# A change to a kernel

A Trainium2 kernel in raw Bass for eight cores. Each change is traced through the code before it is run; then its result is given, and at the end why.

## The inputs

From the reference program:

~~~python
D_MODEL = 1024
BATCH = 8
SEQ = 4096
DEPTH = 1
RET_HEADS = 8
RET_DK = 128
RET_DV = 256
RET_CHUNK = 128
ROPE_BASE = 10000.0
CONV_CH = D_MODEL
CONV_WIDTH = 31
D_FF = 2816
LN_EPS = 1e-5
QK_W = RET_HEADS * RET_DK
V_W = RET_HEADS * RET_DV
SPLIT_POINTS = tuple(int(p) for p in np.cumsum([QK_W, QK_W, V_W, V_W, CONV_CH, CONV_CH, D_MODEL]))
IN_W = 2 * QK_W + 2 * V_W + 2 * CONV_CH + 2 * D_MODEL
def setup_inputs(seed: int = 0) -> dict:
    key = jax.random.key(seed)
    ks = jax.random.split(key, 24)
    beta = (8.0 * DEPTH) ** -0.25
    L = DEPTH
    def nrm(k, shape, scale):
        return jax.random.normal(k, shape, jnp.float32) * scale
    def gain(k, shape):
        return 1.0 + 0.02 * jax.random.normal(k, shape, jnp.float32)
    return {
        "x": jax.random.normal(ks[0], (BATCH, SEQ, D_MODEL), jnp.float32),
        "ffn1_w_gate": nrm(ks[1], (L, D_MODEL, D_FF), D_MODEL ** -0.5),
        "ffn1_w_up": nrm(ks[2], (L, D_MODEL, D_FF), D_MODEL ** -0.5),
        "ffn1_w_down": nrm(ks[3], (L, D_FF, D_MODEL), beta * D_FF ** -0.5),
        "ln1_g": gain(ks[4], (L, D_MODEL)),
        "ln1_b": nrm(ks[5], (L, D_MODEL), 0.02),
        "w_in": nrm(ks[6], (L, D_MODEL, IN_W), D_MODEL ** -0.5),
        "b_in": nrm(ks[7], (L, IN_W), 0.02),
        "ret_gn_g": gain(ks[8], (L, V_W)),
        "conv_k": nrm(ks[9], (L, CONV_WIDTH, 1, CONV_CH), CONV_WIDTH ** -0.5),
        "conv_b": nrm(ks[10], (L, CONV_CH), 0.02),
        "conv_ln_g": gain(ks[11], (L, CONV_CH)),
        "conv_ln_b": nrm(ks[12], (L, CONV_CH), 0.02),
        "w_ret_o": nrm(ks[13], (L, V_W, D_MODEL), beta * V_W ** -0.5),
        "w_conv_o": nrm(ks[14], (L, CONV_CH, D_MODEL), beta * CONV_CH ** -0.5),
        "w_out": nrm(ks[15], (L, D_MODEL, D_MODEL), beta * D_MODEL ** -0.5),
        "ln2_g": gain(ks[16], (L, D_MODEL)),
        "ln2_b": nrm(ks[17], (L, D_MODEL), 0.02),
        "ffn2_w_gate": nrm(ks[18], (L, D_MODEL, D_FF), D_MODEL ** -0.5),
        "ffn2_w_up": nrm(ks[19], (L, D_MODEL, D_FF), D_MODEL ** -0.5),
        "ffn2_w_down": nrm(ks[20], (L, D_FF, D_MODEL), beta * D_FF ** -0.5),
        "ln3_g": gain(ks[21], (L, D_MODEL)),
        "ln3_b": nrm(ks[22], (L, D_MODEL), 0.02),
    }
~~~

## The kernel

This version passes the check below. Parts that the changes do not touch are left out, as marked.

~~~python
from contextlib import ExitStack
import numpy as np
import concourse.bass as bass
import concourse.mybir as mybir
from concourse.bass_utils import run_bass_kernel_spmd
F32 = mybir.dt.float32
BF16 = mybir.dt.bfloat16
AF = mybir.ActivationFunctionType
ALU = mybir.AluOpType
P = 128
D = 1024
SEQ = 4096
TT = 512
NT = SEQ // TT
DFF = 2816
NFC = DFF // P
H = 8
DV = 256
# ... lines 19 to 26 left out
NR = 3
NSH = 3
UPAD = 32
UW = UPAD + SEQ
SHW = TT + 28
# ... lines 32 to 39 left out
NCV = _c
# ... lines 41 to 54 left out
def _ffn_pieces(wg, wu, wd):
    ps = [np.concatenate([_blk(wg, i * P), _blk(wu, i * P)], 1) for i in range(NFC)]
    dn = np.concatenate([_blk(wd, oc * P) for oc in range(8)], 1)
    return ps + [dn[:, i * PC:(i + 1) * PC] for i in range(11)]
def _build_wall(inp):
# ... lines 60 to 64 left out
    wco, wro, wo = inp["w_conv_o"][0], inp["w_ret_o"][0], inp["w_out"][0]
    ps = _ffn_pieces(inp["ffn1_w_gate"][0], inp["ffn1_w_up"][0], inp["ffn1_w_down"][0])
# ... lines 67 to 81 left out
def _build_consts(inp):
    cv = np.zeros((P, NCV), np.float32)
# ... lines 84 to 125 left out
class Sem:
# ... lines 127 to 130 left out
        self.at = {}
# ... lines 132 to 134 left out
    def up(self, inst, key, by=1):
        self.n += by
        self.at[key] = self.n
        inst.then_inc(self.s, by)
    def __getitem__(self, key):
        return self.at.get(key, 1)
JOB = [("1", 6), ("1", 7)] + [("2", i) for i in range(NT - 2)]
def ln_of(f):
    return ("1" if f[0] == "1" else "3", f[1])
def ln_steps(ln):
    return ([("ls1", ln)] + [("lsub", ln, j) for j in range(4)] + [("ls2", ln)] + [("lmul", ln, j) for j in range(4)]
            + [("lno", ln, kc) for kc in range(8)])
def spread(main, side, first, count):
    out = []
    put = 0
    for i, m in enumerate(main):
        out.append(m)
        upto = len(side) * max(0, min(count, i - first + 1)) // count
# ... lines 153 to 158 stand in the diff
        out.append(("dn", f, oc))
        if oc > 0:
            out.append(("st", ln_of(f), oc - 1))
    return out
def head_steps(t, h):
    if h + 1 < H:
        return [("sc", t, h), ("q", t, h + 1), ("F",), ("ds", t, h), ("k", t, h + 1), ("F",), ("gg", t, h + 1, 0), ("o", t, h),
                ("gg", t, h + 1, 1), ("nm", t, h), ("v", t, h + 1), ("F",), ("rt", t, h), ("F",)]
    return [("sc", t, h), ("F",), ("ds", t, h), ("F",), ("o", t, h), ("nm", t, h), ("F",), ("rt", t, h), ("F",)]
def conv_steps(t, cc):
    out = [("cv", t, cc)]
    if cc + NSH < 8:
        out.append(("ush", t, cc + NSH))
    if cc > 0:
        out.append(("st", ("c", t), cc - 1))
    return out
def heads_with(t, f):
    units = [(16, [("gu", f, fc)]) for fc in range(NFC)]
    units += [(NFC, [("dn", f, oc)] + ([("st", ln_of(f), oc - 1)] if oc else [])) for oc in range(8)]
    out = []
# ... lines 179 to 187 stand in the diff
            if h < 2:
                out += conv_steps(t, conv)
                conv += 1
            due += 10 if h < 2 else 17 if h + 1 < H else 27
# ... lines 192 to 195 left out
        out += tags
    return out
def steps():
# ... lines 199 to 240 stand in the diff
              + [("w", PB[n] + h) for h in range(H) for n in ("qk", "gg", "v")]
              + [("w", PB["mg"] + i) for i in range(8)] + [("w", PB["co"] + i) for i in range(4)]
              + [("w", PB["ro"] + i) for i in range(8)] + [("w", PB["wo"] + i) for i in range(4)]
              + [("w", PB["F2"] + i) for i in range(NFP)])
NCS = 16
def casts_at(step):
    kind = step[0]
    if kind == "gu" and step[1][0] == "1" and step[1][1] < 6:
        t, fc = step[1][1], step[2]
        if t < 3:
            return 1 if t == 2 and fc >= 8 and fc % 4 == 0 else 0
        return 1 if t == 3 else 0
    if kind == "dn" and step[1][0] == "1" and step[1][1] < 6:
        return 1 if step[2] % 2 == 0 else 0
    if kind in ("sc", "ds", "o") and step[1] < 2:
# ... lines 256 to 262 stand in the diff
            + ["xb%d" % i for i in range(3)] + ["w%d" % i for i in range(NS1)] + ["f%d" % i for i in range(NS1)] + ["b%d" % i for i in range(NS1)]
            + ["c%d" % i for i in range(NCS)] + ["us%d" % i for i in range(NSH)] + ["sh%d" % i for i in range(NSH)]
            + ["cw"])}
# ... lines 266 to 271 left out
def slots_of(n):
    slot, count, before = [], [], []
    latest, times = {}, {}
    for g in range(n):
        s = g % NS1 if g < 2 * NFP else (g - 2 * NFP + 6) % NS2
        slot.append(s)
        times[s, g < NFP] = times.get((s, g < NFP), 0) + 1
        count.append(times[s, g < NFP])
        before.append(latest.get(s))
        latest[s] = g
    return slot, count, before
def _emit(sems, dmas, tables, dry):
# ... lines 284 to 295 left out
    udram = nc.dram_tensor("udram", [8, P, UW], BF16).ap()
    hb = nc.dram_tensor("hb", [NT, P, 8, TT], BF16).ap()
    hr = nc.dram_tensor("hr", [NT, P, 8, TT], F32).ap()
    hb2 = nc.dram_tensor("hb2", [NT, P, 8, TT], BF16).ap()
    hr2 = nc.dram_tensor("hr2", [NT, P, 8, TT], F32).ap()
    freed, bank_of, use_of = tables["freed"], tables["bank_of"], tables["use_of"]
    done_at, first_at, order = tables["done_at"], tables["first_at"], tables["order"]
    seq = steps()
# ... lines 304 to 306 left out
    with es:
        def sb(name, shape, dt):
            return es.enter_context(nc.sbuf_tensor(name, shape, dt))
        cv = sb("cv", [P, NCV], F32)
        ident = sb("ident", [P, P], BF16)
        ones = sb("ones", [P, P], BF16)
        bvb = sb("bvb", [1, 2048], BF16)
        mask = sb("mskb", [P, P], F32)
        mean = sb("mean", [P, TT], F32)
        var = sb("var", [P, TT], F32)
# ... lines 317 to 332 stand in the diff
            if dt == BF16:
                v = v.bitcast(BF16)
            return v.rearrange("p (a b) -> p a b", b=b)
        ring = at(0, 12288, BF16, PC)
        sgate = at(8192, 4096)
        xb = [at(12288 + 2048 * j, 2048) for j in range(3)]
        xbf, xbf2 = xb[0], xb[1]
# ... lines 340 to 345 stand in the diff
        act3 = [at(28672 + 5632 * j, 5632) for j in range(3)]
        merged = at(28672, 2048)
        sh = at(34304, 3240, BF16, 4 * SHW)
        ust = at(37544, 768)
        qk = at(38312, 1024)
        vbf = at(39336, 1024, BF16, DV)
        rtok = at(40360, 512, BF16, DV)
        tmp = at(40872, 2048, F32)
        scb = at(42920, 256, BF16, P)
        kzb = at(43176, 256, BF16, P)
        Sbf = at(43432, 512, BF16, DV)
        T = at(43944, 768, F32, DV)
        Zst = at(44712, 2048, F32, DV)
# ... lines 359 to 365 stand in the diff
        d_xb = [dmas["xb%d" % i] for i in range(3)]
        d_w = [dmas["w%d" % i] for i in range(NS1)]
        d_f = [dmas["f%d" % i] for i in range(NS1)]
        d_b = [dmas["b%d" % i] for i in range(NS1)]
        d_c = [dmas["c%d" % i] for i in range(NCS)]
        d_us = [dmas["us%d" % i] for i in range(NSH)]
        d_sh = [dmas["sh%d" % i] for i in range(NSH)]
        d_cw = dmas["cw"]
        def cvc(name, i=0):
            return cv[:, CV[name] + i:CV[name] + i + 1]
        def bank(name):
            return ps[:, bank_of.get(name, 0), :]
        def bank16(name):
            return ps[:, bank_of.get(name, 0), :].bitcast(BF16)
        def phase1(f):
            return f[0] == "1" and f[1] < 6
        def resid(f):
            kind, t = f
            if kind == "2":
                return res
            if kind == "c":
                return acc
            if kind == "3":
                return res if t == 7 else acc
            return (acc, res)[t % 2] if t < 6 else acc
        def ffn_resid(f):
            return resid(ln_of(f))
# ... lines 393 to 402 stand in the diff
                uses = [0]
                held = {}
                now = [0]
                def take(name):
                    u = uses[0]
                    uses[0] += 1
                    if dry:
                        order.append(name)
                        bank_of[name] = u % NB
                    if u >= NB:
                        by, value = freed.get(order[u - NB], (s_aev, 1))
                        e.wait_ge(by.s, value)
                    return u % NB
                def piece(inst, i):
                    if (inst, i) not in held:
                        g = len(held)
                        held[inst, i] = g
                        if dry:
                            first_at.setdefault(now[0], []).append(g)
# ... lines 422 to 440 left out
                def gu(f, fc):
                    inst, base, src, _ = ffn_of(f)
                    if fc == 0 and phase1(f):
                        e.wait_ge(d_xb[f[1] % 3].s, 16 * (f[1] // 3 + 1))
                    elif fc == 0 and f[0] == "1":
                        e.wait_ge(d_xc.s, d_xc[f])
                    elif fc == 0:
                        e.wait_ge(d_x2.s, d_x2[f])
                    g = piece(inst, base + fc)
                    dense(("g", f, fc), wv(g, 0, 8, P), src)
                    dense(("u", f, fc), wv(g, 1024, 8, P), src)
                    used(g, ("u", f, fc))
                def dn(f, oc):
                    inst, base, _, act = ffn_of(f)
                    if oc == 0:
                        e.wait_ge(s_un.s, s_un[f, NFC - 1])
                    name = ("d", f, oc)
                    b = take(name)
                    for fc in range(NFC):
                        i, r = divmod(oc * NFC + fc, 16)
                        g = piece(inst, base + NFC + i)
                        mm = e.matmul(ps[:, b, :], lhsT=ring[:, slot_of[g], r * P:(r + 1) * P], rhs=act[:, fc, :],
# ... lines 463 to 478 stand in the diff
                    g = piece(t, PB["glu"] + cc)
                    dense(("ga", t, cc), wv(g, 0, 8, P), xbf)
                    dense(("gb", t, cc), wv(g, 1024, 8, P), xbf)
                    used(g, ("gb", t, cc))
                def conv(t, cc):
                    n = 8 * t + cc
                    e.wait_ge(d_sh[n % NSH].s, 64 * (n // NSH + 1))
                    if cc == 0:
                        e.wait_ge(d_cw.s, 32 * (t + 1))
                    taps = cw[:, cc, :] if cc < 7 else cw7[:, 0, :]
                    b = take(("cv", t, cc))
                    v = sh[:, n % NSH, :].rearrange("p (g w) -> p g w", w=SHW)
                    for m in range(8):
                        for g in range(4):
                            o = (g * 8 + m) * 32
                            inst = e.matmul(ps[32 * g:32 * g + 32, b, :], lhsT=taps[:, o:o + 32], rhs=v[:, g, 4 * m:4 * m + TT],
                                            start=(m == 0), stop=(m == 7))
                    s_grp.up(inst, ("cv", t, cc))
# ... lines 497 to 520 left out
                def scores(t, h):
                    q, k = 2 * (h % 2), 2 * (h % 2) + 1
                    e.wait_ge(s_qadd.s, s_qadd[t, h])
                    e.wait_ge(s_kadd.s, s_kadd[t, h])
# ... lines 525 to 534 left out
                def dstate(t, h):
                    e.wait_ge(s_kzb.s, s_kzb[t, h])
                    e.wait_ge(s_aev.s, s_aev["v", t, h, 1])
# ... lines 538 to 558 left out
                def rtrans(t, h):
                    b = take(("rt", t, h))
                    for c in range(4):
                        e.wait_ge(s_aev.s, s_aev["o", t, h, c])
# ... lines 563 to 571 left out
                def co(t, oc):
                    g = piece(t, PB["co"] + oc // 2)
                    if oc == 0:
                        e.wait_ge(s_lno.s, s_lno[("c", t), 7])
# ... lines 576 to 583 left out
                def wo(t, oc):
                    if oc == 1:
                        return
                    if oc > 1:
                        g = piece(t, PB["wo"] + oc // 2)
                        dense(("wo", t, oc), wv(g, 1024 * (oc % 2), 8, P), merged)
                        used(g, ("wo", t, oc))
                        return
                    g = piece(t, PB["wo"])
                    b = [take(("wo", t, 0)), take(("wo", t, 1))]
                    e.wait_ge(s_mrg.s, s_mrg[t, 6])
                    for j in range(2):
                        w = wv(g, 1024 * j, 8, P)
                        for k in range(7):
                            e.matmul(ps[:, b[j], :], lhsT=w[:, k, :], rhs=merged[:, k, :], start=(k == 0), stop=False)
                    e.wait_ge(s_mrg.s, s_mrg[t, 7])
                    for j in range(2):
                        w = wv(g, 1024 * j, 8, P)
                        s_grp.up(e.matmul(ps[:, b[j], :], lhsT=w[:, 7, :], rhs=merged[:, 7, :], start=False, stop=True), ("wo", t, j))
                    used(g, ("wo", t, 1))
                e.wait_ge(s_init.s, s_init["ones"])
                for i, step in enumerate(seq):
                    now[0] = i
                    kind, a = step[0], step[1:]
                    if kind == "gu":
# ... lines 609 to 616 stand in the diff
                        conv(*a)
                    elif kind in ("q", "k"):
                        qk_proj(*a, "qk".index(kind))
                    elif kind == "gg":
# ... lines 621 to 623 left out
                    elif kind == "sc":
                        scores(*a)
                    elif kind == "ds":
# ... lines 627 to 631 left out
                    elif kind == "gt":
# ... lines 633 to 637 left out
                    elif kind == "wo":
                        wo(*a)
            @block.scalar
            def _(e):
                def evac(name, out, in_, func, **kw):
                    e.wait_ge(s_grp.s, s_grp[name])
# ... lines 644 to 653 stand in the diff
                    name = ("g", f, fc)
                    evac(name, sgt[:, n % NSG, :], bank(name), AF.Silu)
                def dn(f, oc):
                    e.wait_ge(s_dev.s, s_dev["d", f, oc])
                    square(ln_of(f), ffn_resid(f)[:, oc, :], oc)
                def ls1(ln):
                    e.wait_ge(s_stat.s, s_stat[ln, 7])
                    if ln_no[ln] > 0:
                        e.wait_ge(s_mul.s, s_mul[lns[ln_no[ln] - 1], 3])
                    s_msq.up(e.activation(out=msq[:], in_=ps[:, 6, :], func=AF.Square, scale=1.0 / D), ln)
                    s_mean.up(e.activation(out=mean[:], in_=ps[:, 6, :], func=AF.Copy, scale=1.0 / D), ln)
                def ls2(ln):
                    e.wait_ge(s_var.s, s_var[ln])
                    s_std.up(e.activation(out=var[:], in_=var[:], func=AF.Sqrt, bias=cvc("eps")), ln)
                def lno(ln, kc):
                    kind, t = ln
                    src = resid(ln)[:, kc, :]
                    if kind == "3":
                        return
                    e.wait_ge(s_mul.s, s_mul[ln, kc // 2])
                    if kind == "1" and t >= 6:
                        if kc == 0:
                            e.wait_ge(s_grp.s, s_grp["u", ln, NFC - 1])
                        s_lno.up(e.activation(out=xbf2[:, kc, :], in_=src, func=AF.Identity, bias=cvc("ln1_b", kc),
                                              scale=cvc("ln1_g", kc)), (ln, kc))
                        if kc == 7:
                            e.wait_ge(s_lno.s, s_lno[ln, 7])
# ... lines 681 to 684 left out
                    if kc == 0 and kind == "2":
                        e.wait_ge(s_grp.s, s_grp["co", t, 7])
# ... lines 687 to 692 left out
                    if kc == 7:
                        e.wait_ge(s_lno.s, s_lno[ln, 7])
                        d_hb.up(e.dma_start(out=(hb if kind == "1" else hb2)[t], in_=usbf[:]), ln, 16)
                def glu(t, cc):
                    if cc >= 2:
                        e.wait_ge(s_dev.s, s_dev["gb", t, cc - 2])
# ... lines 699 to 704 left out
                def conv(t, cc):
                    if cc == 0:
                        e.wait_ge(d_sa.s, d_sa[("1", 4) if t == 0 else ln_of(JOB[t - 1])])
                    name = ("cv", t, cc)
                    evac(name, acc[:, cc, :], bank(name), AF.Identity, bias=cvc("conv_b", cc), scale=0.5)
                    e.wait_ge(s_aev.s, s_aev[name])
                    square(("c", t), acc[:, cc, :], cc)
# ... lines 712 to 719 left out
                def scores(t, h):
                    if (t, h) == (0, 0):
                        e.wait_ge(s_init.s, s_init["z"])
                    else:
                        e.wait_ge(s_grp.s, s_grp[("o", t, h - 1, 1) if h else ("o", t - 1, 7, 1)])
# ... lines 725 to 728 left out
                    e.wait_ge(s_grp.s, s_grp[name])
# ... lines 730 to 734 left out
                def norm(t, h):
                    e.wait_ge(s_nmr.s, s_nmr[t, h])
                    if (t, h) != (0, 0):
                        e.wait_ge(s_grp.s, s_grp[("rt", t, h - 1) if h else ("rt", t - 1, 7)])
# ... lines 739 to 742 left out
                def gates(t, oc):
                    if oc >= 2:
                        e.wait_ge(s_mrg.s, s_mrg[t, oc - 2])
                    elif oc == 0:
                        e.wait_ge(s_qadd.s, s_qadd[t, 7])
                        e.wait_ge(s_kadd.s, s_kadd[t, 7])
# ... lines 749 to 752 left out
                def wo(t, oc):
                    e.wait_ge(s_dev.s, s_dev["wo", t, oc])
# ... lines 755 to 758 left out
                for step in seq:
# ... lines 760 to 771 left out
                    elif kind == "glu":
                        glu(*a)
                    elif kind == "cv":
                        conv(*a)
# ... lines 776 to 779 left out
                    elif kind == "sc":
                        scores(*a)
                    elif kind == "ds":
# ... lines 783 to 785 left out
                    elif kind == "gt":
                        gates(*a)
                    elif kind == "wo":
                        wo(*a)
                e.wait_ge(d_hb.s, d_hb.n)
                e.wait_ge(d_hx.s, d_hx.n)
            @block.vector
            def _(e):
# ... lines 794 to 804 stand in the diff
                    e.wait_ge(s_aev.s, s_aev["g", f, fc])
                    e.wait_ge(s_grp.s, s_grp[name])
                    s_un.up(e.scalar_tensor_tensor(out=act[:, fc, :], in0=sgt[:, n % NSG, :], scalar=0.5, in1=bank(name),
                                                   op0=ALU.mult, op1=ALU.mult), (f, fc))
# ... lines 809 to 815 stand in the diff
                    elif oc == 0:
                        by = d_la if R is acc else d_ls
                        e.wait_ge(by.s, by[f])
                    e.wait_ge(s_grp.s, s_grp[name])
                    if f[0] == "1":
                        done(e.scalar_tensor_tensor(out=R[:, oc, :], in0=R[:, oc, :], scalar=ALPHA, in1=bank(name),
# ... lines 822 to 829 stand in the diff
                    if ln_no[ln] > 0:
                        e.wait_ge(s_rstd.s, s_rstd[lns[ln_no[ln] - 1]])
                    s_var.up(e.scalar_tensor_tensor(out=var[:], in0=ps[:, 7, :], scalar=1.0 / D, in1=msq[:],
                                                    op0=ALU.mult, op1=ALU.subtract), ln)
                def lsub(ln, j):
                    v = resid(ln)[:, 2 * j:2 * j + 2, :]
# ... lines 836 to 841 stand in the diff
                    s_rstd.up(e.reciprocal(out=rstd[:], in_=var[:]), ln)
                def lmul(ln, j):
                    v = resid(ln)[:, 2 * j:2 * j + 2, :]
                    e.wait_ge(s_rstd.s, s_rstd[ln])
                    e.wait_ge(s_sub.s, s_sub[ln, j])
                    s_mul.up(e.tensor_tensor(out=v, in0=v, in1=rstd[:].unsqueeze(1).to_broadcast([P, 2, TT]), op=ALU.mult), (ln, j))
                def glu(t, cc):
                    n = 8 * t + cc
                    name = ("gb", t, cc)
                    e.wait_ge(s_aev.s, s_aev[name])
                    if n >= NSH:
# ... lines 853 to 861 stand in the diff
                    ta, tb = 2 * n, 2 * n + 1
                    if h == 0 and n == 0:
                        e.wait_ge(d_cst.s, 16 * (t + 1))
                        e.wait_ge(s_dev.s, s_dev["gb", t, 7])
                    e.wait_ge(s_grp.s, s_grp[name])
                    pv = bank(name)
                    if h > 0:
                        e.wait_ge((s_qadd, s_kadd)[n].s, (s_qadd, s_kadd)[n][t, h - 1])
                    e.scalar_tensor_tensor(out=tmp[:, ta, :], in0=pv, scalar=cvc(bn, h), in1=cst[:, 0, :], op0=ALU.add, op1=ALU.mult)
                    e.scalar_tensor_tensor(out=tmp[0:64, tb, :], in0=pv[64:128, :], scalar=cv[0:64, CV[bp] + h:CV[bp] + h + 1],
                                           in1=cst[0:64, 1, :], op0=ALU.add, op1=ALU.mult)
                    done(e.scalar_tensor_tensor(out=tmp[64:128, tb, :], in0=pv[0:64, :], scalar=cv[64:128, CV[bp] + h:CV[bp] + h + 1],
                                                in1=cst[64:128, 1, :], op0=ALU.add, op1=ALU.mult), name)
                def scores(t, h):
                    name = ("sc", t, h)
                    if (t, h) == (0, 0):
                        e.wait_ge(d_mask.s, 16)
                    e.wait_ge(s_grp.s, s_grp[name])
                    s_scb.up(e.tensor_tensor(out=scb[:], in0=bank(name).rearrange("p (c i) -> p c i", i=P),
                                             in1=mask[:].unsqueeze(1).to_broadcast([P, 4, P]), op=ALU.mult), (t, h))
                    freed[name] = (s_scb, s_scb.n)
                def dstate(t, h):
                    if (t, h) == (0, 0):
                        e.wait_ge(s_init.s, s_init["z"])
                    else:
                        e.wait_ge(s_sbf.s, s_sbf[(t, h - 1) if h else (t - 1, 7)])
                    for c in range(4):
                        name = ("ds", t, h, c // 2)
                        if c % 2 == 0:
                            e.wait_ge(s_grp.s, s_grp[name])
# ... lines 892 to 900 left out
                def outp(t, h):
                    for c in range(4):
                        name = ("o", t, h, c // 2)
                        if c % 2 == 0:
                            e.wait_ge(s_grp.s, s_grp[name])
# ... lines 906 to 911 left out
                def norm(t, h):
                    e.wait_ge(s_rs.s, s_rs[t, h])
                    s_nmr.up(e.scalar_tensor_tensor(out=nmr[:], in0=mv[:, :, 0], scalar=-1.0, in1=rs[:], op0=ALU.mult, op1=ALU.mult), (t, h))
                def rgate(t, h):
                    name = ("rt", t, h)
                    e.wait_ge(s_grp.s, s_grp[name])
                    for eb in range(2):
                        ec = 2 * h + eb
                        e.wait_ge(s_aev.s, s_aev["gg", t, h, eb])
                        s_gate.up(e.scalar_tensor_tensor(out=sgate[:, ec, :], in0=bank16(name)[:, eb * TT:(eb + 1) * TT],
                                                         scalar=cvc("gn_g", ec), in1=sgate[:, ec, :], op0=ALU.mult, op1=ALU.mult), (t, ec))
                    freed[name] = (s_gate, s_gate.n)
                def merge(kind, t, oc):
                    name = (kind, t, oc)
                    i = 2 * (oc % 2) + (1 if kind == "co" else 0)
                    e.wait_ge(s_aev.s, s_aev["gc" if kind == "co" else "gr", t, oc])
                    e.wait_ge(s_grp.s, s_grp[name])
                    done(e.scalar_tensor_tensor(out=tmp[:, i, :], in0=tmp[:, i, :], scalar=1.0, in1=bank(name),
                                                op0=ALU.add, op1=ALU.mult), name)
                def wo(t, oc):
                    name = ("wo", t, oc)
                    if oc == 0:
                        e.wait_ge(d_ls.s, d_ls["h", t])
# ... lines 935 to 942 stand in the diff
                for step in seq:
                    kind, a = step[0], step[1:]
                    if kind == "gu":
                        gu(*a, n)
# ... lines 947 to 953 left out
                    elif kind == "ls2":
                        ls2(*a)
                    elif kind == "lmul":
# ... lines 957 to 964 stand in the diff
                        scores(*a)
                    elif kind == "ds":
                        dstate(*a)
# ... lines 968 to 975 left out
                    elif kind == "wo":
                        wo(*a)
            @block.gpsimd
            def _(e):
# ... lines 980 to 987 left out
                def load_f1(g):
                    prior = before_of[g]
                    if prior is not None:
                        e.wait_ge(s_grp.s, s_grp[use_of[prior]])
                        e.wait_ge(d_b[slot_of[g]].s, 16 * count_of[prior])
                    d_f[slot_of[g]].up(e.dma_start(out=ring[:, slot_of[g], :], in_=wall[PB["F1"] + g]), g, 16)
                def rope(t, h, n):
                    name = ("qk"[n], t, h)
                    e.wait_ge(s_dev.s, s_dev[name])
                    inst = e.tensor_tensor(out=qk[:, 2 * (h % 2) + n, :], in0=tmp[:, 2 * n, :], in1=tmp[:, 2 * n + 1, :], op=ALU.add)
                    (s_qadd if n == 0 else s_kadd).up(inst, (t, h))
                def outp(t, h):
                    e.wait_ge(s_ve.s, s_ve[t, h])
                    if (t, h) != (0, 0):
                        e.wait_ge(s_aev.s, s_aev[("o", t, h - 1, 3) if h else ("o", t - 1, 7, 3)])
                    s_rs.up(e.tensor_tensor(out=rs[:], in0=ve[:], in1=half[:], op=ALU.pow), (t, h))
                def merge(t, oc):
                    i = 2 * (oc % 2)
# ... lines 1006 to 1011 stand in the diff
                        return
                    R = resid(ln)
                    if kind == "3":
                        e.wait_ge(s_mul.s, s_mul[ln, kc // 2])
                        g, b = "ln3_g", "ln3_b"
                    else:
                        e.wait_ge(s_lno.s, s_lno[ln, kc])
                        g, b = ("A_g1", "A_b1") if kind == "1" else ("A_g2", "A_b2")
                    s_lnf.up(e.tensor_scalar(out=R[:, kc, :], in0=R[:, kc, :], scalar1=cvc(g, kc), scalar2=cvc(b, kc),
                                             op0=ALU.mult, op1=ALU.add), (ln, kc))
                    if kc == 7 and ln != ("2", 7):
                        e.wait_ge(s_lnf.s, s_lnf[ln, 7])
                        to = {"1": hr, "2": hr2, "3": outT}[kind]
                        (d_sa if R is acc else d_ss).up(e.dma_start(out=to[t], in_=R[:]), ln, 16)
# ... lines 1026 to 1030 left out
                load_f1(2)
                s_init.up(e.memset(identf, 0.0), "i0")
                e.wait_ge(s_init.s, s_init["i0"])
                s_init.up(e.affine_select(out=identf, in_=identf, pattern=[[-1, P]], compare_op=ALU.not_equal,
# ... lines 1035 to 1041 stand in the diff
                e.wait_ge(d_cv.s, 16)
                e.tensor_scalar(out=cv[:, CV["A"]:CV["A"] + 32], in0=cv[:, CV["ln1_g"]:CV["ln1_g"] + 32],
                                scalar1=ALPHA, scalar2=None, op0=ALU.mult)
                s_cva.up(e.tensor_scalar(out=cv[:, CV["Y"]:CV["Y"] + 24], in0=cv[:, CV["bb"]:CV["bb"] + 24],
                                         scalar1=0.5, scalar2=None, op0=ALU.mult), "all")
                e.wait_ge(s_cva.s, s_cva["all"])
                for g in range(3, NS1):
# ... lines 1049 to 1055 stand in the diff
                    for g in sorted(done_at):
                        if done_at[g] == i and g + NS1 < NFP:
                            load_f1(g + NS1)
                    if kind == "gu":
                        f, fc = a
                        if fc == NFC - 1 and f[0] == "1" and f[1] < 3:
                            e.wait_ge(s_grp.s, s_grp["u", f, fc])
                            d_xb[f[1]].up(e.dma_start(out=xb[f[1]][:], in_=xT[f[1] + 3]), 1, 16)
                    elif kind in ("q", "k"):
                        rope(*a, "qk".index(kind))
                    elif kind == "o":
# ... lines 1067 to 1072 stand in the diff
                        e.wait_ge(s_grp.s, s_grp["u", ("1", 5), NFC - 1])
                        d_xc.up(e.dma_start(out=xbf2[:], in_=xT[6]), ("1", 6), 16)
                    if kind == "wo" and a == (0, 2):
                        e.wait_ge(d_hx.s, d_hx["1", 6])
# ... lines 1077 to 1082 stand in the diff
                            if kind == "gu":
                                e.wait_ge(s_grp.s, s_grp["g", a[0], a[1]])
                            elif kind == "dn":
                                e.wait_ge(s_grp.s, s_grp["d", a[0], a[1]])
# ... lines 1087 to 1092 left out
            def _(e):
                def load(g):
                    i = tables["nth"][g]
                    prior = before_of[g]
                    e.wait_ge(s_grp.s, s_grp[use_of[prior]])
                    if prior < NFP:
                        e.wait_ge(d_b[slot_of[prior]].s, 16 * count_of[prior])
# ... lines 1100 to 1109 left out
                def load_cw(t):
                    e.wait_ge(s_grp.s, s_grp["d", JOB[t - 1] if t else ("1", 5), 7])
# ... lines 1112 to 1117 left out
                def store_u(t, cc):
                    n = 8 * t + cc
                    e.wait_ge(s_dev.s, s_dev["gb", t, cc])
                    d_us[n % NSH].up(e.dma_start(out=udram[cc, :, UPAD + t * TT:UPAD + (t + 1) * TT], in_=ust[:, n % NSH, :]), n, 16)
                def load_sh(t, cc):
                    n = 8 * t + cc
                    if n >= NSH:
                        e.wait_ge(s_grp.s, s_grp["cv", (n - NSH) // 8, (n - NSH) % 8])
                    if n == 0:
                        e.wait_ge(d_uz.s, 128)
                    e.wait_ge(d_us[n % NSH].s, 16 * (n // NSH + 1))
                    for s in range(4):
                        src = udram[cc, :, t * TT + 1 + s:t * TT + 1 + s + SHW].rearrange("(g c) w -> c g w", c=32)
# ... lines 1131 to 1134 left out
                def load_job(t):
# ... lines 1136 to 1138 left out
                    prior = JOB[t - 1] if t <= NT else ("2", 6)
                    e.wait_ge(s_grp.s, s_grp["u", prior, NFC - 1])
# ... lines 1141 to 1144 left out
                for i, step in enumerate(seq):
# ... lines 1146 to 1149 left out
                    for g in range(nloads):
                        prior = before_of[g]
                        if g >= NFP and prior is not None and done_at.get(prior) == i:
                            load(g)
                    if kind == "gu":
                        f, fc = a
                        if f in (("1", 0), ("1", 1)) and fc == 14:
                            e.wait_ge(s_grp.s, s_grp["g", f, fc])
# ... lines 1158 to 1162 left out
                    elif kind == "dn":
# ... lines 1164 to 1172 left out
                        if f == ("1", 3) and oc == 0:
                            e.wait_ge(s_grp.s, s_grp["u", ("1", 5), NFC - 1])
# ... lines 1175 to 1185 left out
                    elif kind == "sc":
                        t, h = a
                        if h == 5:
                            f = JOB[t]
                            e.wait_ge(s_lno.s, s_lno[("c", t), 7])
# ... lines 1191 to 1200 left out
                        if h == 7 and t + 1 < NT:
                            e.wait_ge(s_dev.s, s_dev["k", t, 7])
                            d_cst.up(e.dma_start(out=cst[:], in_=csd[t + 1]), t + 1, 16)
                    elif kind == "gt":
# ... lines 1205 to 1207 left out
                        if oc == 7 and t + 1 < NT:
                            e.wait_ge(s_grp.s, s_grp["gc", t, 7])
# ... lines 1210 to 1221 left out
def _prep_inputs(inputs):
    inp = {k: np.asarray(v) for k, v in inputs.items()}
    wall = _build_wall(inp)
    cv, bv, cs, mask, cw = _build_consts(inp)
# ... lines 1226 to 1231 left out
def kernel(**inputs):
    in_maps = _prep_inputs(inputs)
    nc = build_program()
    res = run_bass_kernel_spmd(nc, in_maps, core_ids=list(range(len(in_maps))))
# ... lines 1236 to 1240 left out
~~~

## The check

Each version is built for the chip and then run in the instruction-level simulator with its race detector on. The run must end, and the outputs must be finite and agree with the reference within bounds. A version can fail by a data race, a semaphore race, a deadlock, NaN or inf, wrong values, a read of memory that it has not written, or a refusal by the build. The simulator fills memory that was never written with NaN and refuses most reads of bytes that still belong to an earlier tile.

## Change 1, to the kernel above

~~~diff
--- before.py
+++ after.py
@@ -153,6 +153,9 @@
         out += side[put:upto]
         put = upto
     return out + side[put:]
+def after(main, ln):
+    main = [main[0], ("st", ln, 7), main[1], ("ss", ln)] + main[2:]
+    return main, ln_steps(ln)
 def down_steps(f):
     out = []
     for oc in range(8):
@@ -179,9 +182,11 @@
     given, due = 0, 0.0
     conv = 0
     for h in range(H):
-        if h == 2:
-            out.append(("st", ("c", t), 7))
         for s in head_steps(t, h):
+            if h == 2 and s[0] == "sc":
+                out.append(("st", ("c", t), 7))
+            if h == 2 and s[0] == "ds":
+                out.append(("ss", ("c", t)))
             if s[0] != "F":
                 out.append(s)
                 continue
@@ -199,42 +204,43 @@
     seq = []
     for p in range(2):
         tiles = range(3 * p, 3 * p + 3)
-        main = [("gu", ("1", t), fc) for fc in range(NFC) for t in tiles]
+        main, side = [("gu", ("1", t), fc) for fc in range(NFC) for t in tiles], []
         if p:
-            main.insert(1, ("st", ("1", 2), 7))
-        seq += spread(main, ln_steps(("1", 2)) if p else [], 1, 9)
+            main, side = after(main, ("1", 2))
+        seq += spread(main, side, 3, 9)
         for t in tiles:
-            main = down_steps(("1", t))
+            main, side = down_steps(("1", t)), []
             if t > 3 * p:
-                main.insert(1, ("st", ("1", t - 1), 7))
-            seq += spread(main, ln_steps(("1", t - 1)) if t > 3 * p else [], 1, 8)
+                main, side = after(main, ("1", t - 1))
+            seq += spread(main, side, 3, 8)
     for t in range(NT):
         prior = ("1", 5) if t == 0 else ("2", t - 1)
-        main = [("glu", t, 0), ("st", prior, 7)]
-        for cc in range(1, 8):
+        main = []
+        for cc in range(8):
             main.append(("glu", t, cc))
-            if cc <= NSH:
+            if 1 <= cc <= NSH:
                 main.append(("ush", t, cc - 1))
         main += [("q", t, 0), ("k", t, 0), ("gg", t, 0, 0), ("gg", t, 0, 1), ("v", t, 0)]
-        seq += spread(main, ln_steps(prior), 1, 12)
+        main, side = after(main, prior)
+        seq += spread(main, side, 3, 12)
         main = heads_with(t, JOB[t])
-        seq += spread(main, ln_steps(("c", t)), main.index(("sc", t, 2)), 40)
-        main = [("gt", t, 0), ("st", ln_of(JOB[t]), 7)]
+        seq += spread(main, ln_steps(("c", t)), main.index(("ss", ("c", t))), 38)
+        main = [("gt", t, 0)]
         for oc in range(8):
             if oc + 1 < 8:
                 main.append(("gt", t, oc + 1))
             main += [("co", t, oc), ("ro", t, oc)]
-        seq += spread(main, ln_steps(ln_of(JOB[t])), 1, 14)
+        main, side = after(main, ln_of(JOB[t]))
+        seq += spread(main, side, 3, 14)
         for oc in range(8):
             seq.append(("wo", t, oc))
             if oc > 0:
                 seq.append(("st", ("2", t), oc - 1))
     for f, prior in ((("2", 6), ("2", 7)), (("2", 7), ("3", 6))):
-        main = [("gu", f, fc) for fc in range(NFC)]
-        main.insert(1, ("st", prior, 7))
-        seq += spread(main, ln_steps(prior), 1, 8)
+        main, side = after([("gu", f, fc) for fc in range(NFC)], prior)
+        seq += spread(main, side, 3, 8)
         seq += down_steps(f)
-    seq.append(("st", ("3", 7), 7))
+    seq += [("st", ("3", 7), 7), ("ss", ("3", 7))]
     seq += ln_steps(("3", 7))
     return seq
 CAST_ORDER = ([("w", PB["glu"] + i) for i in range(8)] + [("c", 0), ("c", 1)]
@@ -256,7 +262,7 @@
         return 1
     return 0
 def build_program():
-    names = ("grp aev dev stat ybf ysq mean msq var std rstd sub mul lno lnf qadd kadd scb kzb st sz sbf bn ve mvs rs nmr gate mrg "
+    names = ("grp aev dev stat yad ysq sqa mean msq var std rstd sub mul lno lnf qadd kadd scb kzb st sz sbf bn ve mvs rs nmr gate mrg "
              "init cva un").split()
     sems = {n: Sem("s_" + n) for n in names}
     dmas = {n: Sem("d_" + n) for n in (["cv", "mask", "bv", "uz", "hb", "hx", "la", "ls", "sa", "ss", "xt", "x2", "xc", "cst"]
@@ -317,16 +323,17 @@
         rstd = sb("rstd", [P, TT], F32)
         msq = rstd
         identf = rstd[:, 0:P]
-        ybf = sb("ybf", [P, NR, TT], BF16)
-        ysq = sb("ysq", [P, NR, TT], BF16)
+        ysq = sb("ysq", [P, 2, TT], BF16)
+        ysum = sb("ysum", [P, TT], F32)
+        qsum = sb("qsum", [P, TT], F32)
+        ysb = sb("ysb", [P, TT], BF16)
+        qsb = ysq[:, 0, :]
         sgt = sb("sgt", [P, NSG, TT], F32)
-        st6 = sb("st6", [P, 4, 6], F32)
         mv = sb("mv", [P, 4, 2], F32)
         ve = sb("ve", [P, 4], F32)
         rs = sb("rs", [P, 4], F32)
         nmr = sb("nmr", [P, 4], F32)
         half = sb("half", [P, 4], F32)
-        zcol = sb("zcol", [P, UPAD], BF16)
         U = sb("U", [P, 46760], F32)
         def at(o, n, dt=BF16, b=TT):
             v = U[:, o:o + n]
@@ -340,6 +347,8 @@
         cst = at(16384, 1024, F32)
         cw = at(30720, 3584, BF16, 1024)
         cw7 = at(17408, 512, BF16, 1024)
+        st6 = at(17920, 24, F32, 6)
+        zcol = at(46700, 16, BF16, UPAD)[:, 0, :]
         res = at(18432, 4096, F32)
         acc = at(22528, 4096, F32)
         usbf = at(26624, 2048)
@@ -359,7 +368,7 @@
         ps = es.enter_context(nc.psum_tensor("ps", [P, 8, TT], F32))
         for s in (*sems.values(), *dmas.values()):
             s.begin(nc, es)
-        (s_grp, s_aev, s_dev, s_stat, s_ybf, s_ysq, s_mean, s_msq, s_var, s_std, s_rstd, s_sub, s_mul, s_lno, s_lnf, s_qadd, s_kadd,
+        (s_grp, s_aev, s_dev, s_stat, s_yad, s_ysq, s_sqa, s_mean, s_msq, s_var, s_std, s_rstd, s_sub, s_mul, s_lno, s_lnf, s_qadd, s_kadd,
          s_scb, s_kzb, s_st, s_sz, s_sbf, s_bn, s_ve, s_mvs, s_rs, s_nmr, s_gate, s_mrg, s_init, s_cva, s_un) = sems.values()
         d_cv, d_mask, d_bv, d_uz, d_hb, d_hx, d_la, d_ls, d_sa, d_ss, d_xt, d_x2, d_xc, d_cst = (
             dmas[n] for n in ("cv", "mask", "bv", "uz", "hb", "hx", "la", "ls", "sa", "ss", "xt", "x2", "xc", "cst"))
@@ -393,10 +402,8 @@
         lns = [s[1] for s in seq if s[0] == "ls1"]
         ln_no = {ln: i for i, ln in enumerate(lns)}
         cast_no = {w: i for i, w in enumerate(CAST_ORDER)}
-        def ring_no(ln, kc):
-            return 8 * ln_no[ln] + kc
-        def chunk(n):
-            return lns[n // 8], n % 8
+        def prior_of(ln):
+            return lns[ln_no[ln] - 1] if ln_no[ln] else None
         with nc.Block() as block:
             @block.tensor
             def _(e):
@@ -463,16 +470,15 @@
                                       start=(fc == 0), stop=(fc == NFC - 1))
                         used(g, name)
                     s_grp.up(mm, name)
-                def st(ln, kc):
-                    n = ring_no(ln, kc)
-                    if kc == 0 and ln_no[ln] > 0:
-                        prior = lns[ln_no[ln] - 1]
+                def sums(ln):
+                    prior = prior_of(ln)
+                    if prior is not None:
                         e.wait_ge(s_mean.s, s_mean[prior])
                         e.wait_ge(s_var.s, s_var[prior])
-                    e.wait_ge(s_ybf.s, s_ybf[ln, kc])
-                    e.matmul(ps[:, 6, :], lhsT=ones[:], rhs=ybf[:, n % NR, :], start=(kc == 0), stop=(kc == 7))
-                    e.wait_ge(s_ysq.s, s_ysq[ln, kc])
-                    s_stat.up(e.matmul(ps[:, 7, :], lhsT=ones[:], rhs=ysq[:, n % NR, :], start=(kc == 0), stop=(kc == 7)), (ln, kc))
+                    e.wait_ge(s_yad.s, s_yad[ln, 7])
+                    e.matmul(ps[:, 6, :], lhsT=ones[:], rhs=ysb[:], start=True, stop=True)
+                    e.wait_ge(s_sqa.s, s_sqa[ln, 7])
+                    s_stat.up(e.matmul(ps[:, 7, :], lhsT=ones[:], rhs=qsb, start=True, stop=True), (ln, 7))
                 def glu(t, cc):
                     if cc == 0:
                         e.wait_ge(d_xt.s, d_xt[t])
@@ -609,8 +615,8 @@
                         gu(*a)
                     elif kind == "dn":
                         dn(*a)
-                    elif kind == "st":
-                        st(*a)
+                    elif kind == "ss":
+                        sums(*a)
                     elif kind == "glu":
                         glu(*a)
                     elif kind == "cv":
@@ -644,10 +650,11 @@
                     s_aev.up(e.activation(out=out, in_=in_, func=func, **kw), name)
                     freed[name] = (s_aev, s_aev.n)
                 def square(ln, src, kc):
-                    n = ring_no(ln, kc)
-                    if n >= NR:
-                        e.wait_ge(s_stat.s, s_stat[chunk(n - NR)])
-                    s_ysq.up(e.activation(out=ysq[:, n % NR, :], in_=src, func=AF.Square), (ln, kc))
+                    if kc >= 2:
+                        e.wait_ge(s_sqa.s, s_sqa[ln, max(kc - 2, 1)])
+                    elif kc == 0 and prior_of(ln) is not None:
+                        e.wait_ge(s_stat.s, s_stat[prior_of(ln), 7])
+                    s_ysq.up(e.activation(out=ysq[:, kc % 2, :], in_=src, func=AF.Square), (ln, kc))
                 def gu(f, fc, n):
                     if n >= NSG:
                         e.wait_ge(s_un.s, n - NSG + 1)
@@ -794,11 +801,17 @@
                 def done(inst, name):
                     s_dev.up(inst, name)
                     freed[name] = (s_dev, s_dev.n)
-                def ycast(ln, src, kc):
-                    n = ring_no(ln, kc)
-                    if n >= NR:
-                        e.wait_ge(s_stat.s, s_stat[chunk(n - NR)])
-                    s_ybf.up(e.tensor_copy(out=ybf[:, n % NR, :], in_=src), (ln, kc))
+                def sqadd(ln, kc):
+                    if kc == 0:
+                        return
+                    prior = prior_of(ln)
+                    e.wait_ge(s_ysq.s, s_ysq[ln, kc])
+                    if kc > 1:
+                        e.wait_ge(s_sqa.s, s_sqa[ln, kc - 1])
+                    elif prior is not None:
+                        e.wait_ge(s_sqa.s, s_sqa[prior, 7])
+                    s_sqa.up(e.tensor_tensor(out=qsb if kc == 7 else qsum[:], in0=ysq[:, 0, :] if kc == 1 else qsum[:],
+                                             in1=ysq[:, kc % 2, :], op=ALU.add), (ln, kc))
                 def gu(f, fc, n):
                     name = ("u", f, fc)
                     act = act3[f[1] % 3 if phase1(f) else 0]
@@ -809,7 +822,6 @@
                     freed[name] = (s_un, s_un.n)
                 def dn(f, oc):
                     name = ("d", f, oc)
-                    ln = ln_of(f)
                     R = ffn_resid(f)
                     if oc == 0 and f == ("2", 7):
                         e.wait_ge(s_lnf.s, s_lnf[("2", 7), 7])
@@ -822,8 +834,6 @@
                                                     op0=ALU.mult, op1=ALU.add), name)
                     else:
                         done(e.tensor_tensor(out=R[:, oc, :], in0=R[:, oc, :], in1=bank(name), op=ALU.add), name)
-                    e.wait_ge(s_dev.s, s_dev[name])
-                    ycast(ln, R[:, oc, :], oc)
                 def ls1(ln):
                     e.wait_ge(s_stat.s, s_stat[ln, 7])
                     e.wait_ge(s_msq.s, s_msq[ln])
@@ -836,6 +846,7 @@
                     if j == 0:
                         e.wait_ge(s_mean.s, s_mean[ln])
                         e.wait_ge(s_ysq.s, s_ysq[ln, 7])
+                        e.wait_ge(s_yad.s, s_yad[ln, 7])
                     s_sub.up(e.tensor_tensor(out=v, in0=v, in1=mean[:].unsqueeze(1).to_broadcast([P, 2, TT]), op=ALU.subtract), (ln, j))
                 def ls2(ln):
                     e.wait_ge(s_std.s, s_std[ln])
@@ -853,9 +864,6 @@
                         e.wait_ge(d_us[n % NSH].s, 16 * (n // NSH))
                     s_dev.up(e.scalar_tensor_tensor(out=ust[:, n % NSH, :], in0=tmp[:, 2 * (cc % 2) + 1, :], scalar=1.0,
                                                     in1=tmp[:, 2 * (cc % 2), :], op0=ALU.add, op1=ALU.mult), name)
-                def conv(t, cc):
-                    e.wait_ge(s_aev.s, s_aev["cv", t, cc])
-                    ycast(("c", t), acc[:, cc, :], cc)
                 def rope(t, h, n):
                     name = ("qk"[n], t, h)
                     bn, bp = (("bq", "bqp"), ("bk", "bkp"))[n]
@@ -935,8 +943,6 @@
                     e.wait_ge(s_grp.s, s_grp[name])
                     done(e.scalar_tensor_tensor(out=res[:, oc, :], in0=bank(name), scalar=0.5, in1=res[:, oc, :],
                                                 op0=ALU.mult, op1=ALU.add), name)
-                    e.wait_ge(s_dev.s, s_dev[name])
-                    ycast(("2", t), res[:, oc, :], oc)
                 e.wait_ge(d_cv.s, 16)
                 e.wait_ge(s_cva.s, s_cva["all"])
                 n = 0
@@ -957,8 +963,8 @@
                         lmul(*a)
                     elif kind == "glu":
                         glu(*a)
-                    elif kind == "cv":
-                        conv(*a)
+                    elif kind == "st":
+                        sqadd(*a)
                     elif kind in ("q", "k"):
                         rope(*a, "qk".index(kind))
                     elif kind == "sc":
@@ -1006,6 +1012,26 @@
                     e.wait_ge(s_dev.s, s_dev["ro", t, oc])
                     e.wait_ge(s_dev.s, s_dev["co", t, oc])
                     s_mrg.up(e.tensor_tensor(out=merged[:, oc, :], in0=tmp[:, i, :], in1=tmp[:, i + 1, :], op=ALU.add), (t, oc))
+                def yadd(ln, kc):
+                    if kc == 0:
+                        return
+                    kind, t = ln
+                    prior = prior_of(ln)
+                    R = resid(ln)
+                    if kind == "c":
+                        e.wait_ge(s_aev.s, s_aev["cv", t, kc])
+                    elif kind == "2":
+                        e.wait_ge(s_dev.s, s_dev["wo", t, kc])
+                    else:
+                        e.wait_ge(s_dev.s, s_dev["d", ("1" if kind == "1" else "2", t), kc])
+                    if kc > 1:
+                        e.wait_ge(s_yad.s, s_yad[ln, kc - 1])
+                    elif prior is not None:
+                        e.wait_ge(s_yad.s, s_yad[prior, 7])
+                    if kc == 7 and prior is not None:
+                        e.wait_ge(s_stat.s, s_stat[prior, 7])
+                    s_yad.up(e.tensor_tensor(out=ysb[:] if kc == 7 else ysum[:], in0=R[:, 0, :] if kc == 1 else ysum[:],
+                                             in1=R[:, kc, :], op=ALU.add), (ln, kc))
                 def lno(ln, kc):
                     kind, t = ln
                     if kind == "c":
@@ -1035,7 +1061,7 @@
                                           fill=1.0, base=0, channel_multiplier=1), "i1")
                 e.wait_ge(s_init.s, s_init["i1"])
                 e.tensor_copy(out=ident[:], in_=identf)
-                s_init.up(e.memset(zcol[:], 0.0), "zcol")
+                s_init.up(e.memset(zcol, 0.0), "zcol")
                 s_init.up(e.memset(half[:], -0.5), "half")
                 e.memset(cv[:, CV["eps"]:CV["eps"] + 1], EPS)
                 s_init.up(e.memset(ones[:], 1.0), "ones")
@@ -1049,7 +1075,7 @@
                     load_f1(g)
                 d_bv.up(e.dma_start(out=bvb[:], in_=bvrow), 0, 16)
                 for cc in range(8):
-                    d_uz.up(e.dma_start(out=udram[cc, :, 0:UPAD], in_=zcol[:]), cc, 16)
+                    d_uz.up(e.dma_start(out=udram[cc, :, 0:UPAD], in_=zcol), cc, 16)
                 k = 0
                 for i, step in enumerate(seq):
                     kind, a = step[0], step[1:]
@@ -1067,6 +1093,8 @@
                         outp(*a)
                     elif kind == "ro":
                         merge(*a)
+                    elif kind == "st":
+                        yadd(*a)
                     elif kind == "lno":
                         lno(*a)
                     if kind == "dn" and a == (("1", 3), 0):
@@ -1077,6 +1105,7 @@
                         d_xc.up(e.dma_start(out=xbf2[:], in_=xT[7]), ("1", 7), 16)
                     if kind == "glu" and a == (0, 0):
                         e.wait_ge(s_grp.s, s_grp["d", ("1", 5), 7])
+                        e.wait_ge(d_uz.s, 128)
                         s_init.up(e.memset(Zst[:], 0.0), "z")
                     for _ in range(casts_at(step)):
                         if k < len(CAST_ORDER):
~~~

### Trace

1. Hunks in order.
- `after()` puts `("st", ln, 7)` behind main[0] and `("ss", ln)` behind main[1], and returns the `ln_steps` side list.
- `heads_with` places `st 7` before `sc` and `ss` before `ds` of head 2.
- `steps()` moves the side list's start to index 3 (counts 8, 9, 12, 14), and 38 for the conv norm.
- Semaphores: `ybf` is replaced by `yad`, and `sqa` is added.
- SBUF: `ybf` goes, `ysq` shrinks to 2 slots, `ysum`, `qsum`, `ysb` are added, `qsb` aliases `ysq[:, 0, :]`, `st6` and `zcol` move into `U`.
- PE: `st` becomes `sums`, one matmul each to PSUM banks 6 and 7.
- ACT: `square` has new waits on `s_sqa` and `s_stat`.
- Vector: `ycast` goes, `sqadd` arrives, `lsub` also waits on `s_yad`.
- GpSimd: `yadd` is added, and a `d_uz` wait before the `Zst` memset.

2. Names. The string runs "grp aev dev stat yad ysq sqa mean msq var", and the tuple unpacks `s_stat, s_yad, s_ysq, s_sqa, s_mean, s_msq, s_var`. The orders agree. `s_sqa[ln, 0]` and `s_yad[ln, 0]` never exist; `max(kc - 2, 1)` and `if kc > 1` never ask for them.

3. `ysq` slots. `sqadd(1)` reads slots 0 and 1; `square(2)` and `square(3)` both wait for `sqa[ln, 1]`. `square(4)` waits for `sqa 2`, `square(7)` for `sqa 5`, each the last reader of its slot. `sqadd(7)` writes `qsb` (slot 0) after `sqa 6`, whose instruction read slot 0. The next norm's `square(0)` waits for `s_stat[prior, 7]`, raised by the matmul that reads `qsb`. The data are properly guarded, provided that these waits can be met.

4. `ysum`, `qsum`, `ysb`. `yadd` waits for its own previous sum, for `s_yad[prior, 7]` at kc 1, and for `s_stat[prior, 7]` before overwriting `ysb`. `lsub` rewrites R in place only after `s_ysq[ln, 7]` and `s_yad[ln, 7]`. The removed `s_dev` wait in front of `ycast` is replaced through these, since both producers waited for the write of R. All operands are SBUF, so GpSimd is legal here.

5. Moved buffers. `zcol` at 46700..46716 lies in `Zst` (44712..46760). The memset of `Zst` now waits for `d_uz` at 128 = 8 x 16, so the DMA reads are over. `st6` at 17920..17944 lies in `xb[2]` behind `cw7`, which ends at 17920; its first write follows PE matmuls later than the last reader of `xb[2]`. Shapes: 24/6 gives [P, 4, 6] and 32 bf16 give [P, 32]. SBUF growth is 1024 - 160 = 864 bytes; `NCV` and `NSG` are not printed, so no total is possible.

6. Can the new ACT waits form a cycle? `square(ln, kc)` at step `dn kc` now needs `sqadd(max(kc - 2, 1))`. For kc = 2 that is `sqadd(1)`, which runs on Vector at step `("st", ln, 1)`. `down_steps` emits dn0, dn1, st0, dn2, st1, so this step stands behind dn2: a forward wait. It matters what lies between dn2 and st1.

7. Take tile 1 of phase 0, f = ("1", 1), with ln0 = ("1", 0) and ln1 = ("1", 1). After `after()`, main is: 0 dn0, 1 st(ln0, 7), 2 dn1, 3 ss(ln0), 4 st(ln1, 0), 5 dn2, 6 st(ln1, 1), 7 dn3. The side list has 18 entries: 0 `ls1`, 1..4 `lsub`, 5 `ls2`, 6..9 `lmul`, 10..17 `lno`.

`spread(main, side, 3, 8)` gives upto = 18*(i-2)//8: i=3 gives 2, i=4 gives 4, i=5 gives 54//8 = 6. After dn2 it therefore emits side[4:6], that is `lsub 3` and `ls2` of ln0. The order is dn2, lsub(ln0, 3), ls2(ln0), st(ln1, 1).

8. Each engine over that stretch:
- ACT at dn2: `e.wait_ge(s_dev.s, s_dev["d", f, oc])`, then `square(ln1, ., 2)`, which runs `e.wait_ge(s_sqa.s, s_sqa[ln, max(kc - 2, 1)])`, the key (ln1, 1). ln0 gave 7 increments (kc 1..7), so the value wanted is 8. ACT's `ls2(ln0)`, which raises `s_std`, stands behind this.
- Vector after dn2: `lsub 3` passes. Then `ls2(ln0)` runs `e.wait_ge(s_std.s, s_std[ln])`, value 1. `sqadd(ln1, 1)`, the only source of the eighth `s_sqa`, stands behind this.

ACT waits for Vector's `sqadd`, Vector waits for ACT's `Sqrt`. Could either count be met otherwise? `s_std` rises only in ACT's `ls2`, and ln0 is the first norm, so it is 0. `s_sqa` rises only in `sqadd`, and is 7. Raw Bass keeps each engine's written order, and the Trainium skill's architecture overview says that every engine has its own instruction stream and synchronizes only through semaphores, so nothing can jump ahead.

9. Is the point reached? `square(ln1, 0)` at dn0 waits for `s_stat[ln0, 7]`, also a forward wait: PE needs dn1 and then `ss`, with `sqadd(ln0, 7)` behind Vector's dn0 and `yadd(ln0, 7)` on GpSimd. None of these need ACT beyond tile 0, so that one clears. `ls1` follows `ss`, and `square(1)` has no wait. PE runs dn2, Vector adds it, and both engines arrive at the cycle. Lines 809 to 815 are partly unprinted, but they could only stop the run sooner.

10. Other places. In `wo`, dn of the heads and conv, `st 1` follows its chunk's step with no `ls2` between, so the forward wait clears. Tiles 2, 4 and 5 of the down projection repeat the same order. PSUM banks 6 and 7 are guarded by `s_mean[prior]` and `s_var[prior]`.

11. Weighing: the data ordering holds, and rounding the eight-chunk sums to bf16 looks harmless. The cycle between `square(ln1, 2)` on ACT and `ls2(ln0)` on Vector depends on no timing and comes early, in the second tile's down projection. Forecast: the run should stop there with ACT and Vector waiting on each other.

Verdict before the run: it deadlocks (chance of passing: 3 in 100).

### Result

The version deadlocked.

~~~text
DeadlockException: Deadlock detected!
simulate(): machine quiescent with 5 timeline(s) still parked — deadlock:
  Core 0: ACT waits for DVE, DVE waits for ACT.
  Core 0: ACT is stuck at I-25066 (EventSemaphore, just before kernel.py:657): s_sqa (Sem106) is 7 and must be >= 8. DVE I-29629 (TensorTensor, kernel.py:813) would add 1, but comes 4 instructions after I-29625, where DVE is stuck; 216 more instructions would add to it.
  Core 0: DVE is stuck at I-29625 (EventSemaphore, just before kernel.py:853): s_std (Sem110) is 0 and must be >= 1. ACT I-25069 (Activation, kernel.py:674) would add 1, but comes 3 instructions after I-25066, where ACT is stuck; 31 more instructions would add to it.
  Core 0: PL is stuck at I-35978 (EventSemaphore, just before kernel.py:1046): s_lno (Sem114) is 0 and must be >= 1. ACT I-25074 (Activation, kernel.py:699) would add 1, but comes 8 instructions after I-25066, where ACT is stuck; 191 more instructions would add to it.
  Core 0: PE is stuck at I-1663 (EventSemaphore, just before kernel.py:469): s_dev (Sem102) is 11 and must be >= 12. DVE I-29640 (TensorScalarPtr, kernel.py:833) would add 1, but comes 15 instructions after I-29625, where DVE is stuck; 500 more instructions would add to it.
  Core 0: SP is stuck at I-38009 (EventSemaphore, just before kernel.py:1163): d_sa (Sem141) is 0 and must be >= 16. PL I-36003 (DMACopy, kernel.py:1051) would add 16, but comes 25 instructions after I-35978, where PL is stuck; 11 more instructions would add to it.
~~~

## Trying a fix

Steps 7 and 8 of the trace found this cycle: ACT's `square(ln1, 2)` wants `s_sqa` 8 and has 7; Vector stands at `ls2(ln0)`, wanting `s_std` 1, before `sqadd(ln1, 1)`. Emitting each `st` before the next `dn` in `down_steps` puts the eighth increment ahead of both.

~~~diff
--- before.py
+++ after.py
@@ -160,7 +160,7 @@
     out = []
     for oc in range(8):
-        out.append(("dn", f, oc))
         if oc > 0:
             out.append(("st", ln_of(f), oc - 1))
+        out.append(("dn", f, oc))
     return out
 def head_steps(t, h):
~~~

`square(ln, 2)` at dn2 now needs an `sqadd` of an earlier step, whatever `spread` inserts. `after` then gives dn0, st(ln0, 7), st(ln1, 0), `ss`, dn1, so `ls1` still follows `ss` and `square(ln1, 0)` still clears. Heads, conv and `wo` keep their short forward waits without an `ls2` inside. No space or count changes. Risk remains in the left-out lines and in races or bf16 rounding that the deadlock hid. Chance of passing: 78 in 100.

The patched version passed the check.

The run confirms that placing each `st` before the next `dn` in `down_steps` cures the cycle; the patched version was not run on a chip. With it `ss` stands before `dn 1`, so PE waits for the prior norm's sums before it starts `dn 1`. The forecast's word on the heads guessed at left-out lines of `heads_with`. The patch leaves the `dn` units there as they were, and the run ended.

## Why change 1 failed

The rule is that a wait on another engine's later step is safe only if nothing queued before the awaited increment waits, in turn, for what stands behind the wait. It comes from the code and the Trainium skill's architecture overview: each engine runs its own stream and synchronizes only through semaphores. Before the change, `square` waited for `s_stat` of the chunk `NR` = 3 back, a matmul of an earlier step. A chip would hang too (not run).

The trace in hindsight. Steps 6 to 8 decided it: the forward wait, the side entries 4 and 5 emitted after `dn 2`, and the two counts, as the message has them. One remark in step 9 is false: lines 809 to 815 are not partly unprinted, since the Vector hunk of the diff prints all seven, and their one wait is for ("2", 7) alone. The verdict does not rest on that remark. Step 9's clearing of `square(ln1, 0)` is confirmed, since ACT got to the chunk 2 wait. Step 10's "no `ls2` between" for the heads rested partly on left-out lines of `heads_with`; the patched version keeps that forward wait and its run ended. Step 5's order for `st6` also rested on left-out lines; the patched version keeps `st6` in `U` and passed with the race detector on. Step 11's view that bf16 rounding of the sums is harmless agrees with that run, since `ysb` and `qsb` stay in bf16.

To carry over. When a buffer loses slots and its writer gains a wait on another engine's later step, list both engines' instructions between the wait and the increment it needs, with interleaved side work placed by the real arithmetic, and look for a wait the other way.
